# A change to a kernel

A Trainium2 kernel in raw Bass. Each change is traced through the code before it is run; then its result is given, and at the end why.

## The inputs

From the reference program:

~~~python
D_MODEL = 2048
BATCH = 1
SEQ = 256
DEPTH = 1
CTX_LEN = 256
GRID_W = 64
EPS = 1e-6
N_MOD = 6
CONV_DIM = 2048
CONV_WIDTH = 31
DN_HEADS = 16
DN_DK = 128
DN_DV = 128
DN_QK = DN_HEADS * DN_DK
DN_V = DN_HEADS * DN_DV
SHORT_CONV = 5
CHUNK = 64
PEER_HEADS = 8
PEER_KEYS = 128
PEER_EXPERTS = PEER_KEYS * PEER_KEYS
PEER_QDIM = 256
PEER_HALF = PEER_QDIM // 2
PEER_TOPK = 16
PEER_BLOCK = 128
COL_GLU = 2 * CONV_DIM
COL_QKV = 2 * DN_QK + DN_V
COL_Z = DN_V
COL_AB = 4 * DN_HEADS
COL_BR = 2 * D_MODEL
IN_COLS = COL_GLU + COL_QKV + COL_Z + COL_AB + COL_BR
BRANCH_WIDTH = 1024
N_BRANCH = 3
A_HEADS = 8
A_KEY = 128
A_VAL = BRANCH_WIDTH // A_HEADS
A_FDIM = A_HEADS * A_KEY
A_CHUNK = 64
B_HEADS = 8
B_HDIM = BRANCH_WIDTH // B_HEADS
B_CONV = 4
B_C = 8.0
C_HDIM = 64
C_HEADS = BRANCH_WIDTH // C_HDIM
C_GROUPS = 2
C_STATE = 128
C_CONV = 4
C_CHUNK = 128
C_CONV_DIM = BRANCH_WIDTH + 2 * C_GROUPS * C_STATE
IN_COLS_2 = sum(SPLITS)
_first_inputs = second_inputs
def setup_inputs(seed=0):
    out = dict(first_inputs(seed))
    for name, value in second_inputs(seed + 1).items():
        if name != "x":
            out[name + "_2"] = value
    return out
def setup_inputs(seed=0):
    import zlib
    import numpy as np
    out = dict(_drawn_inputs(seed))
    spreads = {}
    factors = {'conv_b': 3.73,
     'conv_ln_g': 2.973,
     'conv_ln_b': 5.666,
     'dn_norm_g': 3.004,
     'ssd_d_2': 28.961}
    for name, (base, spread) in spreads.items():
        noise = np.random.default_rng([zlib.crc32(name.encode()), seed]).standard_normal(out[name].shape)
        drawn = base * np.exp(spread * noise) if base else spread * noise
        out[name] = jnp.asarray(drawn.astype(out[name].dtype))
    for name, factor in factors.items():
        out[name] = (out[name] * factor).astype(out[name].dtype)
    return out
~~~

## The kernel

This version passes the check below. Parts that the changes do not touch are left out, as marked.

~~~python
import concourse.bass as bass
from concourse import mybir
from contextlib import ExitStack, contextmanager
P = 128
D = 2048
KT = D // P
L = 256
EPS = 1e-6
SLOTS = 4
HEADS = 16
SHORT = 5
WIDTH = 31
ROWW = 64
# ... lines 14 to 31 left out
def flat(ap):
    return ap.rearrange("p s c -> p (s c)")
# ... lines 34 to 37 left out
        self.k, self.first, self.pieces, self.sums, self.bank = k, first, pieces, sums, bank
# ... lines 39 to 73 left out
class Core:
# ... lines 75 to 77 left out
        sem = lambda name: ctx.enter_context(nc.semaphore(name))
        at = -(-nc.sbuf_base // 32) * 32
        self.arena = sb("arena", [P, 200, L])
# ... lines 81 to 85 left out
        self.ident, self.ones = self.cst[:, 0:P], self.cst[:, P:2 * P]
# ... lines 87 to 97 left out
        self.gsum, self.kdec, self.etot, self.negegc = (tables[:, m, :] for m in range(4))
# ... lines 99 to 105 left out
        self.inverse_out, self.rows_out, self.spilled = sem("inverse_blocks_out"), sem("decay_rows_out"), sem("spilled")
# ... lines 107 to 115 left out
    def sem(self, stage, name):
        self.stage_sems[stage].append(self.nc.alloc_semaphore(name))
        return self.stage_sems[stage][-1]
# ... lines 119 to 138 left out
    def t(self, slot, n):
        return self.arena[:, slot:slot + n, :]
# ... lines 141 to 211 left out
    both = k.silu_c[:].rearrange("p (b t) -> p t b", b=2)
# ... lines 213 to 216 left out
        sem = lambda n: k.sem(stage, f"first_{n}")
        cols_in, silu_done, step, kept, turned, own_step, own_read, mods, gains = (sem(n) for n in (
            "cols_in", "mod_silu", "mod_step", "mod_kept", "mod_turned", "mod_own_step", "mod_own_summed", "mods", "gains"))
# ... lines 220 to 488 left out
    src = k.t(64, 16).rearrange("p s (r w) -> p s r w", w=ROWW)
# ... lines 490 to 495 left out
        sem = lambda n: k.sem(stage, f"kv_{n}")
# ... lines 497 to 671 left out
        sem = lambda n: k.sem(stage, f"query_{n}")
# ... lines 673 to 826 left out
        sem = lambda n: k.sem(stage, f"conv_{n}")
        tile_ready, tile_kept, step, kept = (sem(n) for n in ("tile_ready", "tile_kept", "step", "kept"))
        tri_in, a_step, v_step, turned, cums, sign_set, rows_turned, rows_kept = (sem(n) for n in (
            "tri_in", "gate_act", "gate_dve", "turned", "cums", "sign_set", "rows_turned", "rows_kept"))
# ... lines 831 to 1088 left out
CHUNKS = 4
ROW_GAP = CHUNKS * 2 * P
BLOCK_GAP = 32 * ROW_GAP + 32
HEAD_GAP = 4 * BLOCK_GAP
ORDER = ((2, 3, 0, 1), (3, 2, 1, 0))
# ... lines 1094 to 1100 left out
def from_diagonal(pool, dst, src, use, done):
    for b in range(4):
        at = slice(32 * b, 32 * b + 32)
        ins = pool.tensor_copy(dst[at, :, at], src[at, use[b]])
    ins.then_inc(done, 1)
def off_diagonal5(pool, dst, mat, done):
    for d, b, c in ((0, 0, 1), (1, 1, 0), (0, 2, 3), (1, 3, 2)):
        rows, cols = slice(32 * b, 32 * b + 32), slice(32 * c, 32 * c + 32)
        ins = pool.tensor_copy(dst[rows, :, cols], mat[rows, d, :, cols])
    ins.then_inc(done, 1)
def off_diagonal6(pool, dst, mat, done):
    for b, d, cols in ((0, 0, slice(64, 128)), (1, 0, slice(64, 128)), (2, 1, slice(0, 64)), (3, 1, slice(0, 64))):
        rows = slice(32 * b, 32 * b + 32)
        ins = pool.tensor_copy(dst[rows, :, cols], mat[rows, d, :, cols])
    ins.then_inc(done, 1)
# ... lines 1116 to 1118 left out
def delta_prepare(k, w, slot_of, following3, scratch):
# ... lines 1120 to 1122 left out
    four_d = lambda slot: flat(k.t(slot, 4)).rearrange("p (d c t) -> p d c t", c=4, d=2)
    grow, e, m_ = ([four_d(at + 4 * b) for b in range(2)] for at in (144, 152, 64))
# ... lines 1125 to 1130 stand in the diff
    four = lambda b: k.ps[b][:].rearrange("p (c t) -> p c t", t=P)
    n5, n6, d5, r5, d6, r6 = (flat(k.t(144 + 2 * m, 2)).rearrange("p (c t) -> p c t", t=P) for m in range(6))
# ... lines 1133 to 1135 left out
    key = lambda h: flat(k.t(80 + 2 * h, 2)).rearrange("p (c t) -> p c t", t=P)
    query = lambda h: flat(k.t(160 + h, 1)).rearrange("p (c t) -> p c t", t=P)
    gsum4 = k.gsum.rearrange("p (c d h) -> p c d h", c=CHUNKS, d=2)
    percol = lambda ap, h, c, d: ap[:, 32 * c + 16 * d + h:32 * c + 16 * d + h + 1]
# ... lines 1140 to 1144 left out
    with k.part() as (stage, block):
        sem = lambda n: k.sem(stage, f"prep_{n}")
        sem2 = lambda n: [sem(f"{n}{b}") for b in range(2)]
        mask_in, diff_done, relu_done, e_done, eg_done, kk_ready, n_done, attn_done, qg_done, masked, zeroed = (
            sem(n) for n in ("mask_in", "diff_done", "relu_done", "decay_done", "row_exp_done", "kk_ready",
                             "matrix_done", "attn_done", "qg_done", "attn_masked", "blocks_zeroed"))
        grow_in, m_out, aq_out, blk_in = (sem2(n) for n in ("rows_in", "matrix_out", "attn_out", "blocks_in"))
        sub_step, sub_done = sem2("sub_step"), sem2("sub_done")
        late_zeroed = sem("late_zeroed")
        first_in, first_set = sem("first_head_in"), sem("first_head_set")
        @block.sync
        def _(sp):
            sp.wait_ge(k.rows_out, 16 * 8)
            def rows_in(h):
# ... lines 1159 to 1161 left out
                src = bass.AP(scratch["g"].tensor, h * ROW_GAP, [[0, P], [1, ROW_GAP]])
                sp.dma_start(grow[h % 2].rearrange("p d c t -> p (d c t)"), src).then_inc(grow_in[h % 2], 16)
            def blocks_in(n, chunks):
# ... lines 1165 to 1178 stand in the diff
            sp.dma_start(k.dt_raw[:], k.i["cst"][:, 256 + 14 * P:256 + 16 * P]).then_inc(mask_in, 16)
            rows_in(1)
            for j in range(tiles):
# ... lines 1182 to 1192 left out
                        sp.dma_start(scratch["aq"][h], aq[h % 2]).then_inc(aq_out[h % 2], 16)
                if j >= 2:
# ... lines 1195 to 1210 stand in the diff
                    for b in range(2):
                        sp.wait_ge(m_out[b], 16 * HEADS // 2)
                    sp.wait_ge(attn_done, HEADS)
                    sp.wait_ge(qg_done, HEADS)
                    sp.wait_ge(k.inverse_out, 32 * 2)
                    sp.dma_start(flat(k.t(FIRST_MAT, 4)), matrix_of(scratch["m"], 0)).then_inc(first_in, 16)
                    for m, dst in enumerate((first_turned, first_plain)):
# ... lines 1218 to 1255 left out
        def _(act):
# ... lines 1257 to 1288 left out
            def differences(h, d):
# ... lines 1290 to 1292 left out
                for c in range(CHUNKS):
                    ins = act.activation(e[h % 2][:, d, c, :], grow[h % 2][:, d, c, :], ACT.Relu,
# ... lines 1295 to 1297 left out
            def decays(h, d):
                act.wait_ge(relu_done, h + 1)
                for c in range(CHUNKS):
                    ins = act.activation(e[h % 2][:, d, c, :], e[h % 2][:, d, c, :], ACT.Exp,
# ... lines 1302 to 1324 left out
        @block.gpsimd
# ... lines 1326 to 1332 stand in the diff
                    at = bass.AP(x.tensor, x.offset + rows * 32 + cols,
                                 [list(x.ap[0]), [66 * half, pairs], [32, half], [1, half]])
                    pool.memset(at, 0.0)
# ... lines 1336 to 1342 stand in the diff
                    r, c = slice(t + 1, 32), slice(0, t)
                    p = prod[1][:, 0:(31 - t) * t].rearrange("p (i j) -> p i j", j=t)
                    if t > 1:
                        pool.wait_ge(sub_step[1], steps[0])
                    pool.tensor_tensor(p, v[:, r, t:t + 1].broadcast_to([P, 31 - t, t]),
                                       v[:, t:t + 1, c].broadcast_to([P, 31 - t, t]), ALU.mult).then_inc(sub_step[1], 1)
                    steps[0] += 1
# ... lines 1350 to 1357 stand in the diff
            clear(0)
            clear(1)
            substitute(1, 2)
            for b in range(2):
# ... lines 1362 to 1370 stand in the diff
            pool.wait_ge(first_in, 48)
            from_diagonal(pool, d5, first_plain, PLAIN, first_set)
            off_diagonal5(pool, n5, first_mat, first_set)
            from_diagonal(pool, r5, first_turned, TURNED, first_set)
            off_diagonal6(pool, n6, first_mat, first_set)
            from_diagonal(pool, d6, first_plain, PLAIN6, first_set)
            from_diagonal(pool, r6, first_turned, TURNED6, first_set)
        @block.vector
        def _(dve):
# ... lines 1380 to 1383 left out
            def differences(h):
                dve.wait_ge(grow_in[h % 2], 16 * (h // 2 + 1))
                if h >= 2:
                    dve.wait_ge(attn_done, h - 1)
                for d in range(2):
                    ins = dve.tensor_tensor(e[h % 2][:, d], gsum4[:, :, d, h:h + 1].broadcast_to([P, CHUNKS, P]),
                                            grow[h % 2][:, d], ALU.subtract)
                ins.then_inc(diff_done, 1)
# ... lines 1392 to 1399 left out
            def attention(h):
# ... lines 1401 to 1403 left out
                dve.tensor_tensor(wide(attn[h % 2]), qk, wide(e[h % 2][:, :, 0:2]), ALU.mult).then_inc(attn_done, 1)
                dve.tensor_tensor(wide(qg[h % 2]), wide(qg[h % 2]), q, ALU.mult).then_inc(qg_done, 1)
            def causal(h):
                if h == 0:
                    dve.wait_ge(mask_in, 16)
                dve.wait_ge(attn_done, h + 1)
# ... lines 1410 to 1418 stand in the diff
                        if t < 30:
                            dve.wait_ge(sub_step[0], steps[0])
                        dve.tensor_tensor(p, v[:, r, t:t + 1].broadcast_to([P, t, 31 - t]),
                                          v[:, t:t + 1, c].broadcast_to([P, t, 31 - t]), ALU.mult).then_inc(sub_step[0], 1)
                        steps[0] += 1
                        dve.wait_ge(sub_step[0], steps[0])
                        dve.tensor_tensor(v[:, r, c], v[:, r, c], p, ALU.add).then_inc(sub_step[0], 1)
                        steps[0] += 1
                        if t > 1:
                            yield
                    dve.wait_ge(sub_step[0], steps[0])
                    if n > 0:
                        dve.wait_ge(k.inverse_out, 96)
                    dve.tensor_copy(turned[0].rearrange("p (i j) -> p i j", j=32),
                                    v.rearrange("p i j -> p j i")).then_inc(sub_done[0], 1)
                    yield
            sub = substitute()
            left = [60]
            for i in range(halves):
                low(i // 2, i % 2)
                room = 3
# ... lines 1440 to 1442 left out
                for h in at_half(i, 4):
                    matrices(h)
                    room = 0
                for h in at_half(i, 5):
                    attention(h)
                    room = 0
# ... lines 1449 to 1456 stand in the diff
            for _ in range(left[0]):
# ... lines 1458 to 1460 left out
def delta_scan(k, y_slot, gate_slot, z_slot, hi_slot, lo_slot, scratch):
    nc = k.nc
    four = lambda ap: ap.rearrange("p (c t) -> p c t", t=P)
    both = lambda ap: ap.rearrange("p (d c t) -> p d c t", d=2, t=P)
    flat4 = lambda ap: ap.rearrange("p c t -> p (c t)")
    at = lambda slot, n: flat(k.t(slot, n))
# ... lines 1467 to 1476 stand in the diff
    vst = [four(at(180 + 2 * b, 2)) for b in range(2)]
    aq = [at(184 + 4 * b, 4) for b in range(2)]
    attn, qg = ([a[:, 512 * m:512 * m + 512].rearrange("p (d c t) -> p d c t", c=2, d=2) for a in aq] for m in range(2))
    pair = at(192, 2).rearrange("p (m d t) -> p m d t", m=2, d=2)
    state, vn = ([pair[:, m, d, :] for d in range(2)] for m in range(2))
    key = lambda h: four(flat(k.t(80 + 2 * h, 2)))
    bank = lambda b: four(k.ps[b][:])
    S, O = (0, 1), (2, 3)
    o = lambda h: k.t(lo_slot + h, 1)[:, 0, :]
    square, root = k.t(194, 1)[:, 0, :], k.t(195, 1)[:, 0, :]
    W0, W1, X5, T0, T1, Y5, Z5, X6, N, Z6 = range(10)
    sums = lambda h: k.ps[4 + (USES * (h + 1) + (N if h + 1 < HEADS else W0)) % 4][:, 0:L]
    def side(n, use):
        return bank(4 + (USES * n + use) % 4)
    def ahead(n, use):
        if n == 0 and use in (T0, T1):
            return bank(O[use - T0])
        return side(n - 1, use)
    col = lambda ap, h, d: ap.rearrange("p (c d h) -> p c d h", c=CHUNKS, d=2)[:, :, d, h:h + 1].broadcast_to([P, CHUNKS, P])
    percol = lambda ap, h, c, d: ap[:, 32 * c + 16 * d + h:32 * c + 16 * d + h + 1]
    quarter = lambda b: slice(32 * b, 32 * b + 32)
    LOW, HIGH = slice(0, 64), slice(64, 128)
    with k.part() as (stage, block):
        sem = lambda n: k.sem(stage, f"dn_{n}")
        sem2 = lambda n: [sem(f"{n}{d}") for d in range(2)]
        zeroed, mat_in, y_in = (sem(n) for n in ("invt_zeroed", "matrix_in", "y_in"))
# ... lines 1503 to 1516 stand in the diff
            def matrix_in(n):
# ... lines 1518 to 1521 left out
            def inverses_in(n):
# ... lines 1523 to 1525 left out
                for m, (dst, done) in enumerate(((turned, turned_in), (plain, plain_in))):
                    sp.dma_start(dst[n % 2].rearrange("p d c t -> p (d c) t"),
                                 compact_inverse(scratch["inv"], n, m)).then_inc(done[n % 2], 16)
            def values_in(n):
                if n >= 2:
                    sp.wait_ge(tr_ready, n - 1)
                sp.dma_start(flat4(vst[n % 2]), scratch["v"][:, 2 * n:2 * n + 2].rearrange("p s c -> p (s c)")).then_inc(v_in[n % 2], 16)
            def attention_in(n):
                if n >= 2:
                    sp.wait_ge(o_ready, n - 1)
# ... lines 1536 to 1552 left out
        def _(pool):
            pool.wait_ge(zeroed, 1)
            for b in range(4):
                ins = pool.tensor_copy(invt[0][quarter(b), :, :, quarter(b)], first_turned[quarter(b)])
            ins.then_inc(invt_set, 1)
            for n in range(1, HEADS):
                pool.wait_ge(plain_in[n % 2], 16 * ((n + 1) // 2))
                pool.wait_ge(x5_ready, n)
                from_diagonal(pool, d5, plain[n % 2], PLAIN, d5_set)
                pool.wait_ge(mat_in, 16 * n)
                off_diagonal5(pool, n5, mat, n5_set)
# ... lines 1564 to 1566 left out
                from_diagonal(pool, r5, turned[n % 2], TURNED, r5_set)
                if n < 2:
                    pool.wait_ge(zeroed, n + 1)
# ... lines 1570 to 1576 stand in the diff
                pool.wait_ge(x6_ready, n)
                off_diagonal6(pool, n6, mat, n6_set)
                from_diagonal(pool, d6, plain[n % 2], PLAIN6, d6_set)
                pool.wait_ge(z6_ready, n)
# ... lines 1581 to 1597 stand in the diff
            def level(out, lhs, rhs, ready):
                for c in range(CHUNKS):
                    mm = pe.matmul(out[:, c, :], lhs[:, c, :], rhs[:, c, :], start=True, stop=True)
                mm.then_inc(ready, 1)
            def x5_(n):
                if n >= 1:
                    pe.wait_ge(n5_set, n)
                if n >= 1:
                    pe.wait_ge(d5_set, n)
                if n >= 3:
                    pe.wait_ge(rooted, n - 2)
                elif n >= 1:
                    pe.wait_ge(vtok_done, n)
                level(ahead(n, X5), n5, d5, x5_ready)
            def y5_(n):
# ... lines 1613 to 1620 stand in the diff
                level(ahead(n, Z5), x5, r5, z5_ready)
            def x6_(n):
                if n >= 1:
                    pe.wait_ge(n6_set, n)
                if n >= 1:
                    pe.wait_ge(d6_set, n)
# ... lines 1627 to 1633 stand in the diff
                    pe.wait_ge(r6_set, n)
                pe.wait_ge(x6_kept, n + 1)
                pe.wait_ge(y5_kept, n + 1)
# ... lines 1637 to 1680 stand in the diff
                    pe.wait_ge(vn_done[d], 4 * h + s + 1)
# ... lines 1682 to 1693 stand in the diff
                    pe.wait_ge(vtok_done, h + 3)
                if h == HEADS - 1:
                    pe.wait_ge(rooted, h)
# ... lines 1697 to 1731 stand in the diff
            def vnew(h, s):
                for d in range(2):
                    act.wait_ge(new_ready[d], 4 * h + s + 1)
                    act.copy(vn[d], bank(S[d])[:, 1, :]).then_inc(vn_done[d], 1)
            def values(n):
                act.wait_ge(tr_ready, n + 1)
                if n >= 2:
                    for d in range(2):
                        act.wait_ge(new_ready[d], 4 * (n - 1))
                act.copy(vtok[n % 2], ahead(n, T1)).then_inc(vtok_done, 1)
            def x5_out(n):
# ... lines 1743 to 1745 left out
                act.copy(x5, ahead(n, X5)).then_inc(x5_kept, 1)
# ... lines 1747 to 1811 left out
        def _(dve):
            def scaled(n, dst, table, done):
                dve.wait_ge(tr_ready, n + 1)
                for d in range(2):
                    dve.tensor_tensor(dst[:, d], ahead(n, T0), col(table, n, d), ALU.mult).then_inc(done, 1)
            def y5_out(n):
# ... lines 1818 to 1820 left out
                y = ahead(n, Y5)
                dve.tensor_copy(d6[quarter(1), :, quarter(0)], y[quarter(1), :, quarter(0)])
                dve.tensor_copy(d6[quarter(2), :, quarter(3)], y[quarter(2), :, quarter(3)]).then_inc(y5_kept, 1)
            def z5_out(n):
# ... lines 1825 to 1828 left out
                z = ahead(n, Z5)
                for b in (1, 3):
                    dve.tensor_copy(invt[n % 2][quarter(b), 1, :, quarter(b - 1)], z[quarter(b), :, quarter(b - 1)])
                dve.tensor_copy(r6[quarter(1), :, quarter(0)], z[quarter(1), :, quarter(0)]).then_inc(z5_kept[1], 1)
# ... lines 1833 to 1848 stand in the diff
                    dve.wait_ge(snew_ready[d], 3 * h + s + 1)
                    if s == 0:
                        dve.tensor_copy(state[d], bank(S[d])[:, 2, :]).then_inc(s_done[d], 1)
                    else:
                        dve.wait_ge(s_done[d], 3 * h + s)
                        if s == 2:
                            dve.wait_ge(o_ready2[d], h + 1)
                        dve.scalar_tensor_tensor(out=state[d], in0=state[d], scalar=percol(k.etot, h, c, d),
                                                 in1=bank(S[d])[:, 2, :], op0=ALU.mult, op1=ALU.add).then_inc(s_done[d], 1)
            def outputs(h):
                dve.wait_ge(o_ready, h + 1)
                for c in range(2):
                    dve.tensor_copy(o(h)[:, c * P:(c + 1) * P], bank(O[c])[:, 0, :]).then_inc(o_kept, 1)
# ... lines 1862 to 1876 left out
            for b in range(2):
                dve.memset(invt[b].rearrange("p d c t -> p (d c t)"), 0.0).then_inc(zeroed, 1)
# ... lines 1879 to 1892 stand in the diff
                    scaled(n, ksc[n % 2], k.kdec, ksc_done)
# ... lines 1894 to 1905 stand in the diff
                    dve.tensor_tensor(k.staged(1, 0), k.raw(0)[:, 0:1024], k.staged(0, 0), ALU.subtract).then_inc(k.lo_done, 1)
# ... lines 1907 to 1910 left out
                if 1 <= h < 5:
# ... lines 1912 to 1914 left out
                    dve.tensor_tensor(k.t(y_slot + 4 * q, 4), k.t(y_slot + 4 * q, 4), k.t(gate_slot + 4 * q, 4),
                                      ALU.mult).then_inc(gated, 1)
# ... lines 1917 to 1919 left out
def output_stage(k, weights, o_hi, o_lo, br_slot, y_slot, x_slot, following3, x_saved):
# ... lines 1921 to 1929 left out
    with k.part() as (stage, block):
        sem = lambda n: k.sem(stage, f"outs_{n}")
        rooted15, inverted15, normed15, high15, low15 = (sem(n) for n in (
            "last_root", "last_root_inverted", "last_normed", "last_high", "last_low"))
        x_in, gated, merged, m_high, m_low, x_done, squared, spread, summed, root, inverted, row_ready, scaled, t_high, t_low = (
# ... lines 1935 to 2128 left out
def expert_input(k, u, pair_slot, q_slot, key_slot, score_slot, w_slot, acts_dram, v):
# ... lines 2130 to 2139 left out
    i1t, i2t, wt = row(192), row(193), row(194)
# ... lines 2141 to 2146 left out
    with k.part() as (stage, block):
        sem = lambda n: k.sem(stage, f"peer_{n}")
        scored, copied, step, tail, exp_done, turned, columns, hots, placed, hots_read, kept = (sem(n) for n in (
# ... lines 2150 to 2154 left out
        def _(sp):
            def load(t0, g, r):
                src = u[t0 + r] if isinstance(g, int) else u[bass.ds(g * SLOTS + (t0 + r), 1)].rearrange("a p n -> (a p) n")
# ... lines 2158 to 2491 left out
        added, x_in, kept, kept2, turned = (k.sem(stage, f"expert_{n}") for n in (
            "added", "x_in", "tokens0_kept", "tokens1_kept", "turned"))
# ... lines 2494 to 2499 left out
        both, ones_gains = k.norm_cols[:, 0:16], k.norm_cols[:, 16:48].rearrange("p (m c) -> p m c", c=2)
        total = lambda m: k.t(sum_slot + m, 1)[:, 0, :]
        scaled = lambda m: k.t(scaled_slot + m, 1)[:, 0, :]
# ... lines 2503 to 2686 left out
def dt_product(k, h_slot):
    H = 16
# ... lines 2689 to 2705 left out
F_AT, BX_AT, Q_AT, I_AT, XBC_AT, ZA_AT, BZ_AT, CZ_AT = 64, 72, 80, 88, 96, 108, 116, 124
# ... lines 2707 to 2710 left out
def mixers(k, w, following3, sum_slot, pair_slot, plain_slot, x_saved):
# ... lines 2712 to 2716 left out
    H, G, SH, W = 8, 2, 16, 4
# ... lines 2718 to 2723 left out
    vtok = flat(k.t(64, 8)).rearrange("p (t h c) -> p t h c", t=2, h=H)
# ... lines 2725 to 2728 left out
    key, q, qk = flat(k.t(keys, 8)), flat(k.t(Q_AT, 8)), flat(k.t(qks, 8))
# ... lines 2730 to 2762 left out
        sem = lambda n: k.sem(stage, f"mix_{n}")
# ... lines 2764 to 2767 left out
        rgw_in, lam_a, lam_v, rg_conv, gated, sig, rg_a, rg_x, rg_r, rg_th, rg_root, rg_u, rg_h, rg_out = (sem(n) for n in (
            "rg_weights_in", "lam_act", "lam_dve", "rg_conv", "rg_gates_ready", "rg_sigmoids", "rg_act", "rg_x", "rg_r",
            "rg_th", "rg_root", "rg_u", "rg_h", "rg_out"))
        masks_in, turned, vtok_done, diff_done, e_done, qk_done, scored, masked, summed, off_ready, off_done, o_ready, o_done = (
            sem(n) for n in ("masks_in", "turned", "vtok_done", "diff_done", "e_done", "qk_done", "scored", "masked",
                             "summed", "off_ready", "off_done", "o_ready", "o_done"))
# ... lines 2774 to 2780 left out
        n_act, n_dve, row_set, scaled, h_high, h_low, wdt_in, wdt_high, wdt_low, dt_ready, final_done, x_out = (sem(n) for n in (
            "norm_act", "norm_dve", "row_set", "norm_scaled", "h_high", "h_low", "wdt_in", "wdt_high", "wdt_low", "dt_ready",
            "final_done", "x_out"))
# ... lines 2784 to 3483 left out
        sem = lambda n: k.sem(stage, f"final_{n}")
        last_gates, x_in, gated, added, squared, prescaled, summed, root, inverted, row_ready, scaled, stored = (sem(n) for n in (
            "last_gates", "x_in", "gated", "added", "squared", "prescaled", "summed", "root", "inverted", "row_ready",
            "scaled", "stored"))
# ... lines 3488 to 3601 left out
def program(nc, inputs, out):
    with ExitStack() as ctx:
# ... lines 3604 to 3614 left out
        scratch = {n: nc.dram_tensor(f"delta_{n}", shape, F32).ap() for n, shape in (
# ... lines 3616 to 3728 left out
~~~

## The check

Each version is built for the chip and then run in the instruction-level simulator with its race detector on. The run must end, and the outputs must be finite and agree with the reference within bounds. A version can fail by a data race, a semaphore race, a deadlock, NaN or inf, wrong values, a read of memory that it has not written, or a refusal by the build. The simulator fills memory that was never written with NaN and refuses most reads of bytes that still belong to an earlier tile.

## Change 1, to the kernel above

~~~diff
--- before.py
+++ after.py
@@ -1125,6 +1125,7 @@
     aq = [flat(k.t(72 + 4 * b, 4)) for b in range(2)]
     attn, qg = ([a[:, 512 * m:512 * m + 512].rearrange("p (d c t) -> p d c t", c=2, d=2) for a in aq] for m in range(2))
     blk, turned = ([flat(k.t(at, 4)) for at in two] for two in ((180, 176), (184, 192)))
+    blk_of = lambda n: flat(k.t(156, 4)) if n == 2 else blk[n % 2]
     prod = [k.t(188 + b, 1)[:, 0, :] for b in range(2)]
     wide = lambda ap: ap.rearrange("p d c t -> p d (c t)")
     incl = k.dt_raw[:].rearrange("p (d t) -> p d t", d=2).unsqueeze(2).broadcast_to([P, 2, 2, P])
@@ -1165,14 +1166,16 @@
                 b, d = n // 2, n % 2
                 for m in range(2):
                     sp.wait_ge(m_out[m], 16 * 4 * (b + 1))
-                if n >= 2:
-                    sp.wait_ge(k.inverse_out, 32 if n == 3 else 64)
+                if n == 2:
+                    sp.wait_ge(attn_done, HEADS)
+                if n == 3:
+                    sp.wait_ge(k.inverse_out, 32)
                 for c in chunks:
-                    sp.dma_start(blk[n % 2][32 * c:32 * c + 32].rearrange("p (i j) -> p i j", j=32),
+                    sp.dma_start(blk_of(n)[32 * c:32 * c + 32].rearrange("p (i j) -> p i j", j=32),
                                  blocks_of(scratch["m"], b, d, c)).then_inc(blk_in[n % 2], 16)
             def inverse_out(n):
                 sp.wait_ge(sub_done[n % 2], n // 2 + 1)
-                for m, src in enumerate((blk[n % 2], turned[n % 2])):
+                for m, src in enumerate((blk_of(n), turned[n % 2])):
                     dst = bass.AP(scratch["inv"].tensor, (4 * m + n) * P * 1024, [[1024, P], [1, 1024]])
                     sp.dma_start(dst, src).then_inc(k.inverse_out, 16)
             rows_in(0)
@@ -1195,16 +1198,17 @@
                     sp.wait_ge(k.lo_done, 2 * (s + j - 2) + 2)
                     sp.dma_start(k.raw(j % 2), w[j]).then_inc(k.raw_loaded[j % 2], 16)
                 if 17 <= j < 21:
-                    blocks_in(1, [j - 17])
                     blocks_in(0, [j - 17])
+                if 19 <= j < 23:
+                    blocks_in(1, [j - 19])
+                if j in (33, 34):
+                    blocks_in(2, (2 * j - 66, 2 * j - 65))
                 if j == 33:
                     inverse_out(1)
-                if j in (34, 35):
-                    blocks_in(3, (2 * j - 68, 2 * j - 67))
-                if j == 36:
+                if j in (35, 36):
+                    blocks_in(3, (2 * j - 70, 2 * j - 69))
+                if j == 37:
                     inverse_out(0)
-                if j in (37, 38):
-                    blocks_in(2, (2 * j - 74, 2 * j - 73))
                 if j == 47:
                     inverse_out(3)
                 if j == 42:
@@ -1326,7 +1330,7 @@
         def _(pool):
             def clear(n):
                 pool.wait_ge(blk_in[n % 2], 64 * (n // 2 + 1))
-                x = blk[n % 2]
+                x = blk_of(n)
                 for half in (16, 8, 4, 2, 1):
                     pairs = 16 // half
                     rows, cols = (half, 0) if n % 2 == 0 else (0, half)
@@ -1336,7 +1340,7 @@
                 diag = bass.AP(x.tensor, x.offset, [list(x.ap[0]), [33, 32]])
                 pool.memset(diag, 1.0).then_inc(zeroed, 1)
             steps = [0]
-            def substitute(n, cleared, between=None):
+            def substitute(n, cleared):
                 v = blk[1].rearrange("p (i j) -> p i j", j=32)
                 pool.wait_ge(zeroed, cleared)
                 for t in range(1, 31):
@@ -1350,8 +1354,6 @@
                     pool.wait_ge(sub_step[1], steps[0])
                     pool.tensor_tensor(v[:, r, c], v[:, r, c], p, ALU.add).then_inc(sub_step[1], 1)
                     steps[0] += 1
-                    if t == between:
-                        clear(2)
                 pool.wait_ge(sub_step[1], steps[0])
                 pool.tensor_copy(turned[1].rearrange("p (i j) -> p i j", j=32),
                                  v.rearrange("p i j -> p j i")).then_inc(sub_done[1], 1)
@@ -1362,9 +1364,10 @@
                 pool.wait_ge(m_out[b], 16 * 8)
                 pool.wait_ge(attn_done, HEADS)
             pool.memset(flat(k.t(144, 8)), 0.0)
-            pool.memset(flat(k.t(152, 8)), 0.0).then_inc(late_zeroed, 1)
+            pool.memset(flat(k.t(152, 4)), 0.0).then_inc(late_zeroed, 1)
+            clear(2)
             clear(3)
-            substitute(3, 3, 10)
+            substitute(3, 4)
             pool.wait_ge(sub_done[1], 2)
             pool.wait_ge(late_zeroed, 1)
             pool.wait_ge(zeroed, 4)
@@ -1410,9 +1413,9 @@
                 dve.tensor_tensor(attn[h % 2], attn[h % 2], incl, ALU.mult).then_inc(masked, 1)
             steps = [0]
             def substitute():
-                v = blk[0].rearrange("p (i j) -> p i j", j=32)
                 for n in (0, 2):
-                    dve.wait_ge(zeroed, 4 if n else 1)
+                    v = blk_of(n).rearrange("p (i j) -> p i j", j=32)
+                    dve.wait_ge(zeroed, 3 if n else 1)
                     for t in range(30, 0, -1):
                         r, c = slice(0, t), slice(t + 1, 32)
                         p = prod[0][:, 0:t * (31 - t)].rearrange("p (i j) -> p i j", j=31 - t)
@@ -1449,8 +1452,8 @@
                 for h in at_half(i, 6):
                     causal(h)
                     room = 1
-                if 44 <= i < 72 or i >= 79:
-                    room = min(room, left[0] - 30 if i < 72 else 2)
+                if 44 <= i < 72 or i >= 74:
+                    room = min(room, left[0] - 30 if i < 72 else 1 + i % 2)
                     for _ in range(min(room, left[0])):
                         next(sub)
                         left[0] -= 1
@@ -1467,10 +1470,11 @@
     mat = both(at(16, 4))
     invt = [both(at(20 + 4 * b, 4)) for b in range(2)]
     ksc = [both(at(28 + 4 * b, 4)) for b in range(2)]
-    kneg, wt = both(at(36, 4)), both(at(40, 4))
+    rest = [at(36, 1)[:, P * d:P * d + P] for d in range(2)]
     plain, turned = ([at(44 + 2 * m + b, 1).rearrange("p (d c t) -> p d c t", d=2, t=32) for b in range(2)] for m in range(2))
     USES = 10
-    n5, n6, d5, r5, d6, r6, x5, x6 = (four(at(144 + 2 * m, 2)) for m in range(8))
+    n5, n6, d5, r5, d6, r6 = (four(at(144 + 2 * m, 2)) for m in range(6))
+    x5, x6 = four(at(40, 2)), four(at(42, 2))
     first_turned = k.t(FIRST_TURNED, 1).rearrange("p s (d c t) -> p (s d) c t", d=2, t=32)
     first_v = four(at(FIRST_V, 2))
     vtok = [four(at(176 + 2 * b, 2)) for b in range(2)]
@@ -1503,14 +1507,14 @@
         v_in, aq_in, plain_in, turned_in = (sem2(n) for n in ("v_in", "attn_in", "inverse_in", "inverse_turned_in"))
         n5_set, n6_set, d5_set, r5_set, d6_set, r6_set, invt_set = (sem(n) for n in (
             "n5_set", "n6_set", "d5_set", "r5_set", "d6_set", "r6_set", "invt_set"))
-        tr_ready, ksc_done, kneg_done, vtok_done, w_ready, o_ready, o_kept, gated = (sem(n) for n in (
-            "turned", "k_scaled", "k_negated", "v_kept", "w_ready", "o_ready", "o_kept", "gated"))
+        tr_ready, ksc_done, vtok_done, o_ready, o_kept, gated = (sem(n) for n in (
+            "turned", "k_scaled", "v_kept", "o_ready", "o_kept", "gated"))
         squared, summed, rooted, inverted, o_gated, normed, o_high, o_low = (sem(n) for n in (
             "o_squared", "o_summed", "o_root", "o_root_inverted", "o_gated", "o_normed", "o_high", "o_low"))
         o_ready2 = sem2("o_state_read")
         x5_ready, x5_kept, y5_ready, y5_kept, z5_ready, x6_ready, x6_kept, z6_ready = (sem(n) for n in (
             "x5_ready", "x5_kept", "y5_ready", "y5_kept", "z5_ready", "x6_ready", "x6_kept", "z6_ready"))
-        z5_kept, z6_kept, w_kept = (sem2(n) for n in ("z5_kept", "z6_kept", "w_kept"))
+        z5_kept, z6_kept, ks_ready, rest_done = (sem2(n) for n in ("z5_kept", "z6_kept", "keys_on_state", "values_less_state"))
         new_ready, vn_done, snew_ready, s_done = (sem2(n) for n in ("new_ready", "vn_done", "snew_ready", "s_done"))
         @block.sync
         def _(sp):
@@ -1570,7 +1574,6 @@
                 else:
                     for d in range(2):
                         pool.wait_ge(new_ready[d], 4 * (n - 1))
-                    pool.wait_ge(w_ready, n - 1)
                 for b in range(4):
                     ins = pool.tensor_copy(invt[n % 2][quarter(b), :, :, quarter(b)], turned[n % 2][quarter(b)])
                 ins.then_inc(invt_set, 1)
@@ -1581,17 +1584,17 @@
                 from_diagonal(pool, r6, turned[n % 2], TURNED6, r6_set)
         @block.tensor
         def _(pe):
-            def turn(n):
+            def turn_keys(n):
+                if n >= 1:
+                    for d in range(2):
+                        pe.wait_ge(z6_kept[d], n)
+                for c in range(CHUNKS):
+                    pe.transpose(ahead(n, T0)[:, c, :], key(n)[:, c, :], k.ident[:])
+            def turn_values(n):
                 if n == 0:
                     pe.wait_ge(k.first_v_in, 16)
                 else:
                     pe.wait_ge(v_in[n % 2], 16 * ((n + 1) // 2))
-                if n >= 1:
-                    for d in range(2):
-                        pe.wait_ge(z6_kept[d], n)
-                    pe.wait_ge(w_kept[0], n)
-                for c in range(CHUNKS):
-                    pe.transpose(ahead(n, T0)[:, c, :], key(n)[:, c, :], k.ident[:])
                 for c in range(CHUNKS):
                     mm = pe.transpose(ahead(n, T1)[:, c, :], (first_v if n == 0 else vst[n % 2])[:, c, :], k.ident[:])
                 mm.then_inc(tr_ready, 1)
@@ -1613,8 +1616,6 @@
                 if n >= 1:
                     pe.wait_ge(r5_set, n)
                 pe.wait_ge(x5_kept, n + 1)
-                if n >= 1:
-                    pe.wait_ge(w_kept[1], n)
                 level(ahead(n, Y5), r5, x5, y5_ready)
             def z5_(n):
                 pe.wait_ge(x5_kept, n + 1)
@@ -1627,7 +1628,6 @@
                 pe.wait_ge(y5_kept, n + 1)
                 if n >= 1:
                     pe.wait_ge(ksc_done, 2 * (n + 1))
-                    pe.wait_ge(kneg_done, 2 * (n + 1))
                 level(ahead(n, X6), n6, d6, x6_ready)
             def z6_(n):
                 if n >= 1:
@@ -1637,44 +1637,33 @@
                 for d in range(2):
                     pe.wait_ge(z5_kept[d], n + 1)
                 level(ahead(n, Z6), x6, r6, z6_ready)
-            def w_(h):
-                pe.wait_ge(x6_kept, h + 1)
-                if h == 0:
-                    pe.wait_ge(ksc_done, 2)
-                    pe.wait_ge(kneg_done, 2)
+            def on_state(h, s):
                 for d in range(2):
-                    for c in ORDER[d][1:]:
-                        mm = pe.matmul(side(h, W0 + d)[:, c, :], kneg[:, d, c, :], invt[h % 2][:, d, c, :], start=True,
-                                       stop=True)
-                mm.then_inc(w_ready, 1)
+                    c = ORDER[d][s]
+                    pe.wait_ge(s_done[d], 3 * h + s)
+                    pe.matmul(bank(S[d])[:, 0, :], key(h)[:, c, :], state[d], start=True, stop=True).then_inc(ks_ready[d], 1)
+            def queries(h, s):
+                if s == 2:
+                    pe.wait_ge(aq_in[h % 2], 16 * (h // 2 + 1))
+                    if h > 0:
+                        pe.wait_ge(o_kept, 2 * h)
+                for d in range(2):
+                    c = ORDER[d][s]
+                    mm = pe.matmul(bank(O[c])[:, 0, :], state[d], qg[h % 2][:, d, c, :], start=(s == 2), stop=False)
+                    if s == 2:
+                        mm.then_inc(o_ready2[d], 1)
             def new(h, s):
                 if s == 0:
                     pe.wait_ge(invt_set, h + 1)
                     pe.wait_ge(vtok_done, h + 1)
                     for d in range(2):
                         pe.wait_ge(z6_kept[d], h + 1)
-                if s == 1:
-                    for d in range(2):
-                        pe.wait_ge(w_kept[d], h + 1)
-                if s == 2:
-                    pe.wait_ge(aq_in[h % 2], 16 * (h // 2 + 1))
-                    if h > 0:
-                        pe.wait_ge(o_kept, 2 * h)
                 for d in range(2):
                     c = ORDER[d][s]
                     if s > 0:
-                        pe.wait_ge(s_done[d], 3 * h + s)
-                    mm = pe.matmul(bank(S[d])[:, 1, :], invt[h % 2][:, d, c, :], vtok[h % 2][:, c, :], start=True,
-                                   stop=(s == 0))
-                    if s > 0:
-                        mm = pe.matmul(bank(S[d])[:, 1, :], wt[:, d, c, :], state[d], start=False, stop=True)
-                    mm.then_inc(new_ready[d], 1)
-                if s >= 2:
-                    for d in range(2):
-                        c = ORDER[d][s]
-                        mm = pe.matmul(bank(O[c])[:, 0, :], state[d], qg[h % 2][:, d, c, :], start=(s == 2), stop=False)
-                        if s == 2:
-                            mm.then_inc(o_ready2[d], 1)
+                        pe.wait_ge(rest_done[d], 3 * h + s)
+                    pe.matmul(bank(S[d])[:, 1, :], invt[h % 2][:, d, c, :], rest[d] if s > 0 else vtok[h % 2][:, c, :],
+                              start=True, stop=True).then_inc(new_ready[d], 1)
             def old(h, s):
                 for d in range(2):
                     c = ORDER[d][s]
@@ -1682,12 +1671,12 @@
                     if s < 3:
                         pe.matmul(bank(S[d])[:, 2, :], ksc[h % 2][:, d, c, :], vn[d], start=True,
                                   stop=True).then_inc(snew_ready[d], 1)
-                if s >= 2:
-                    for d in range(2):
-                        c = ORDER[d][s]
-                        mm = pe.matmul(bank(O[c])[:, 0, :], vn[d], attn[h % 2][:, d, c, :], start=False, stop=(s == 3))
-                    if s == 3:
-                        mm.then_inc(o_ready, 1)
+            def within(h, s):
+                for d in range(2):
+                    c = ORDER[d][s]
+                    mm = pe.matmul(bank(O[c])[:, 0, :], vn[d], attn[h % 2][:, d, c, :], start=False, stop=(s == 3))
+                if s == 3:
+                    mm.then_inc(o_ready, 1)
             def norm_sums(h):
                 pe.wait_ge(squared, h + 1)
                 if h + 2 < HEADS:
@@ -1697,35 +1686,46 @@
                 pe.matmul(sums(h), k.ones[:], square, start=True, stop=True).then_inc(summed, 1)
             x5_(0)
             y5_(0)
-            turn(0)
+            turn_keys(0)
+            turn_values(0)
             z5_(0)
             x6_(0)
             z6_(0)
             for h in range(HEADS):
                 after = h + 1 < HEADS
                 new(h, 0)
-                w_(h)
+                if after:
+                    x5_(h + 1)
+                if h == 0:
+                    pe.wait_ge(ksc_done, 2)
                 old(h, 0)
                 if after:
-                    x5_(h + 1)
+                    turn_keys(h + 1)
+                on_state(h, 1)
+                if after:
+                    turn_values(h + 1)
                 new(h, 1)
                 if after:
-                    turn(h + 1)
+                    y5_(h + 1)
                 old(h, 1)
                 if after:
-                    y5_(h + 1)
+                    z5_(h + 1)
+                on_state(h, 2)
+                queries(h, 2)
                 new(h, 2)
                 if after:
-                    z5_(h + 1)
+                    x6_(h + 1)
                 old(h, 2)
-                if after:
-                    x6_(h + 1)
+                within(h, 2)
                 if h > 0:
                     norm_sums(h - 1)
+                on_state(h, 3)
+                queries(h, 3)
                 new(h, 3)
                 if after:
                     z6_(h + 1)
                 old(h, 3)
+                within(h, 3)
             norm_sums(HEADS - 1)
         @block.scalar
         def _(act):
@@ -1833,16 +1833,12 @@
             def z6_out(n):
                 dve.wait_ge(z6_ready, n + 1)
                 dve.tensor_copy(invt[n % 2][HIGH, 1, :, LOW], ahead(n, Z6)[HIGH, :, LOW]).then_inc(z6_kept[1], 1)
-            def w_kept_(h):
-                dve.wait_ge(w_ready, h + 1)
+            def less_state(h, s):
                 for d in range(2):
-                    src = side(h, W0 + d)
-                    if d == 1:
-                        ins = dve.tensor_copy(wt[:, d, 0:3, :], src[:, 0:3, :])
-                    else:
-                        dve.tensor_copy(wt[:, d, 3, :], src[:, 3, :])
-                        ins = dve.tensor_copy(wt[:, d, 0:2, :], src[:, 0:2, :])
-                    ins.then_inc(w_kept[d], 1)
+                    c = ORDER[d][s]
+                    dve.wait_ge(ks_ready[d], 3 * h + s)
+                    dve.scalar_tensor_tensor(out=rest[d], in0=bank(S[d])[:, 0, :], scalar=percol(k.negegc, h, c, d),
+                                             in1=vtok[h % 2][:, c, :], op0=ALU.mult, op1=ALU.add).then_inc(rest_done[d], 1)
             def new_state(h, s):
                 for d in range(2):
                     c = ORDER[d][s]
@@ -1879,14 +1875,13 @@
             y5_out(0)
             z5_out(0)
             z6_out(0)
-            scaled(0, kneg, k.negegc, kneg_done)
             scaled(0, ksc[0], k.kdec, ksc_done)
             for h in range(HEADS):
                 n = h + 1
-                w_kept_(h)
                 new_state(h, 0)
                 if h > 1:
                     normalize(h - 2)
+                less_state(h, 1)
                 if h > 0:
                     gate(h - 1)
                 if n < HEADS:
@@ -1894,12 +1889,14 @@
                 new_state(h, 1)
                 if n < HEADS:
                     y5_out(n)
-                    scaled(n, kneg, k.negegc, kneg_done)
+                less_state(h, 2)
                 if h > 1:
                     low(h - 2)
                 new_state(h, 2)
                 if n < HEADS:
                     z5_out(n)
+                less_state(h, 3)
+                if n < HEADS:
                     z6_out(n)
                 else:
                     dve.wait_ge(k.hi_done, 2 * k.raws + 1)
~~~

### Trace

1. Hunks in order.
   - Prep: `blk_of(2)` names slots 156–159, and block DMAs move (n=0 at j=17–20, n=1 at 19–22, n=2 at 33–34, n=3 at 35–36). `inverse_out(0)` moves to j=37.
   - Pool: the late memset shrinks to 152–155, and `clear(2)` runs before `clear(3)`. DVE waits `zeroed` 3 for n=2 and paces from i=74.
   - Scan: `kneg`, `wt` and the W matmuls go. `rest` is at slot 36, x5/x6 at 40–43. `turn` is split, and `on_state`, `queries`, `within` and `less_state` are new. The PE and DVE orders change.

2. Does block set 2 overwrite live data? `e` starts at 152 with 4 slots per buffer, so 156–159 is `e[1]`. Its last readers are the matrices and `attention(h)`. `blocks_in(2)` waits `m_out` 128 on both buffers and `attn_done` 16, so head 15 is finished. The shortened memset stops at 155, clear of the incoming DMA. d6 and r6 occupy 152–155 and are still zeroed.

3. Can `blk_in[0]` be met by the wrong increments? Pool's `clear(0)` waits 64, and n=2 adds another 64. SP issues n=2 only after attn_done 16. DVE meets `zeroed` 1 at i=46, and that follows Pool's wait. `m_out` for heads 0–7 at j=17 and 0–15 at j=33 suggests about four halves per head, placing attention(15) near i=65, after 46. The increment is therefore ordered after the first wait. `clear(2)` waits 128 = 64+64, with chunks (0,1) and (2,3).

4. Does SP stall at j=33? w[33] is loaded before the blocks, so DVE may run through i=67, which covers attention(15) at the inferred pace. The head-15 matrix store must have been issued by j=33. Head 7 was stored by j=17, and eight heads at two tiles each give 33. The storing lines are left out, so this is not proved.

5. Substitution counts. `zeroed` goes 1, 2, 3, 4 for clears 0, 1, 2, 3. DVE's 3 means clear(2); Pool's `substitute(3, 4)` means clear(3). `blocks_in(3)` waits `inverse_out` 32, and only inverse_out(1) has been issued, so slot 176 is free. n=2 no longer uses slot 180.

6. DVE's last n=2 step waits `inverse_out` 96, which needs inverse_out(3) at j=47. Loading w[47] needs the low of i=91. Steps from i=74 go 1,2,1,2, so 30 steps take 20 halves and end at i=93. The old pace of 2 from i=79 also ended at 93. By then low 91 is done, and Pool's part needs nothing from the blocked DVE step. No cycle.

7. Arithmetic. Formerly wt = knegᵀ·invt and new = invtᵀ·v + wtᵀ·state. Now `on_state` gives key·state as [token, value], `less_state` gives negegc·that + vtok, and `new` multiplies by invt. `percol` index 32c+16d+h matches the (c d h) layout of `col`. Chunk s=0 has no prior state and uses vtok. The values agree.

8. Bank S[d] sequence: `new` writes region 1, ACT copies it (vn_done), `old` writes region 2, DVE reads it (s_done), `on_state` writes region 0, DVE reads it (rest_done), then the next `new`. Each PE write waits for the preceding reader. Counts: s_done 3h+s, ks_ready 3h+s, rest_done 3h+s. For h=0, s=1: 1, 1, 1. For h=15, s=3: 48, 48, 48. At the next head's s=0 the last reads were already covered by PE's waits. `less_state` has one PSUM tensor input, which is legal for VectorE.

9. Bank O: queries(2) starts both banks (c=0 for d0, c=1 for d1), then within(2), queries(3), within(3). Only the first write in each bank has start. It waits `o_kept` 2h. At h=0 the T0/T1 readers in those banks are covered by `ksc_done` 2 and `vtok_done` 1.

10. Side banks with W uses gone, in indexes modulo 4.
    - T1(n) at 10h+4 now follows Z5(h) at 10h−4; `z6_(h)` already waited both z5_kept.
    - Y5 at 10h+5 follows X6(h) at 10h−3; `z6_` waited x6_kept.
    - T0 at 10h+3 follows Z6(h); z6_kept is waited.
    - X5 at 10h+2 follows the norm at 10h−2; `rooted` n−2 is waited. For n=2 it follows T1(1), covered by vtok_done 2.
    - X6 follows T0 (ksc_done), Z5 follows X5 (x5_kept), Z6 follows Y5 (y5_kept), N follows T1 (vtok_done).
    - The last sum at index 160 follows 148 and waits rooted 15.

11. SBUF reuse. `rest[d]` is rewritten after ks_ready of the next `on_state`, and the Trainium skill says matmuls complete in program order, so the previous `new` has read it. vtok gained a DVE reader. `values(n)` waits new_ready 4(n−1), whose last `new` waited rest_done, so less_state(n−2,3) is finished. Removing Pool's w_ready wait leaves invt readers covered by the same new_ready. vn survives through `within`, because the next `new` is later on PE. state is overwritten only after snew_ready from a later PE matmul, and at s=2 also after o_ready2.

12. Could PE and DVE wait on each other? For middle head h:
    - new0, x5, old0 release new_state 0.
    - turn_keys needs z6_kept from the previous iteration, then on_state1 releases less_state 1; turn_values releases ksc.
    - new1, y5, old1 release new_state 1 and y5_out; z5 and on_state2 release less_state 2.
    - x6 before old2 needs y5_kept and ksc_done 2(h+2), both issued on DVE before new_state 2.
    - less_state 3 releases new3 and z6, and z5_out precedes it. Every edge points forward. For h=15 less_state 3 still runs outside the conditional.

13. The ACT order is left out. The old PE placed x5 before new1, so x5's `rooted` wait must be served before vnew(h,1). vnew(h,0) can run, since new0 precedes x5. x5_out may stand either side of vnew1, because new1 precedes y5. x6 and z5 have the same freedom.

14. x5/x6 moved to unzeroed slots. `act.copy(x5, ahead(n, X5))` writes x5 whole; the x6 copy is left out, as is any late DMA on 40–43. The keys at 80+2h are now read through head h rather than h−1; outputs of head h are written after o_ready, but other writers of those slots are not printed.

15. Weighing: no printed line fails. The riskiest new access is the n=2 load over `e[1]`, closed by `sp.wait_ge(attn_done, HEADS)`. In the scan it is `less_state` in bank S[d], closed by ks_ready and rest_done. Residual risk lies in the hidden x6 copy and the hidden matrix stores. The version is expected to pass.

Verdict before the run: it passes the check (chance of passing: 79 in 100).

### Result

The version passed the check. It also gave the right result on a Trainium2 chip.

## Why change 1 passed

A near version failed with a data race:

~~~text
RaceCondition: Single-core race (core 0)
WRITE(arena) without proper synchronization with prior op READ(arena) that updates inverse_blocks_out to 112, but this WRITE only waited on inverse_blocks_out >= 96. The prior op is SDMA packets on HWDGE queue of SP (qSPDynamicHW) engines 0,1,2,3,4,5,6,7,8,9,10,11,12,13,14,15 (#321 on engine 0).
Prior Instruction I-8899 :  SP DMACopy wait:S[prep_sub_done0]>=2 out=[dt.float32@delta_inv_set+262144:[[1024, 128], [1, 1024]]] in=[dt.float32@arena_set+39936:[[51200, 128], [1, 1024]]] queue=qSPDynamicHW mode=Copy oob_is_err=True cce_op=AluOpType.bypass single_packet=False ant_dge_precooked=True  update:S[inverse_blocks_out]+=16
[cut]
~~~

From that version to this one (the hunks that bear on the fault; 13 others are left out):

~~~diff
--- before.py
+++ after.py
@@ -1471,8 +1471,9 @@
     invt = [both(at(20 + 4 * b, 4)) for b in range(2)]
     ksc = [both(at(28 + 4 * b, 4)) for b in range(2)]
-    kneg, wt = both(at(36, 4)), both(at(40, 4))
+    rest = [at(36, 1)[:, P * d:P * d + P] for d in range(2)]
     plain, turned = ([at(44 + 2 * m + b, 1).rearrange("p (d c t) -> p d c t", d=2, t=32) for b in range(2)] for m in range(2))
     USES = 10
-    n5, n6, d5, r5, d6, r6, x5, x6 = (four(at(144 + 2 * m, 2)) for m in range(8))
+    n5, n6, d5, r5, d6, r6 = (four(at(144 + 2 * m, 2)) for m in range(6))
+    x5, x6 = four(at(40, 2)), four(at(42, 2))
     first_turned = k.t(FIRST_TURNED, 1).rearrange("p s (d c t) -> p (s d) c t", d=2, t=32)
     first_v = four(at(FIRST_V, 2))
@@ -1657,26 +1659,10 @@
                     for d in range(2):
                         pe.wait_ge(z6_kept[d], h + 1)
-                if s == 1:
-                    for d in range(2):
-                        pe.wait_ge(w_kept[d], h + 1)
-                if s == 2:
-                    pe.wait_ge(aq_in[h % 2], 16 * (h // 2 + 1))
-                    if h > 0:
-                        pe.wait_ge(o_kept, 2 * h)
                 for d in range(2):
                     c = ORDER[d][s]
                     if s > 0:
-                        pe.wait_ge(s_done[d], 3 * h + s)
-                    mm = pe.matmul(bank(S[d])[:, 1, :], invt[h % 2][:, d, c, :], vtok[h % 2][:, c, :], start=True,
-                                   stop=(s == 0))
-                    if s > 0:
-                        mm = pe.matmul(bank(S[d])[:, 1, :], wt[:, d, c, :], state[d], start=False, stop=True)
-                    mm.then_inc(new_ready[d], 1)
-                if s >= 2:
-                    for d in range(2):
-                        c = ORDER[d][s]
-                        mm = pe.matmul(bank(O[c])[:, 0, :], state[d], qg[h % 2][:, d, c, :], start=(s == 2), stop=False)
-                        if s == 2:
-                            mm.then_inc(o_ready2[d], 1)
+                        pe.wait_ge(rest_done[d], 3 * h + s)
+                    pe.matmul(bank(S[d])[:, 1, :], invt[h % 2][:, d, c, :], rest[d] if s > 0 else vtok[h % 2][:, c, :],
+                              start=True, stop=True).then_inc(new_ready[d], 1)
             def old(h, s):
                 for d in range(2):
@@ -1837,14 +1834,10 @@
                 dve.wait_ge(z6_ready, n + 1)
                 dve.tensor_copy(invt[n % 2][HIGH, 1, :, LOW], ahead(n, Z6)[HIGH, :, LOW]).then_inc(z6_kept[1], 1)
-            def w_kept_(h):
-                dve.wait_ge(w_ready, h + 1)
+            def less_state(h, s):
                 for d in range(2):
-                    src = side(h, W0 + d)
-                    if d == 1:
-                        ins = dve.tensor_copy(wt[:, d, 0:3, :], src[:, 0:3, :])
-                    else:
-                        dve.tensor_copy(wt[:, d, 3, :], src[:, 3, :])
-                        ins = dve.tensor_copy(wt[:, d, 0:2, :], src[:, 0:2, :])
-                    ins.then_inc(w_kept[d], 1)
+                    c = ORDER[d][s]
+                    dve.wait_ge(ks_ready[d], 3 * h + s)
+                    dve.scalar_tensor_tensor(out=rest[d], in0=bank(S[d])[:, 0, :], scalar=percol(k.negegc, h, c, d),
+                                             in1=vtok[h % 2][:, c, :], op0=ALU.mult, op1=ALU.add).then_inc(rest_done[d], 1)
             def new_state(h, s):
                 for d in range(2):
~~~

Change 1 moves the third block set to slots 156–159, so `inverse_out(2)` now stores from there. The old scan layout, `four(at(144 + 2 * m, 2)) for m in range(8)`, puts x5 at 156–157 and x6 at 158–159. The near version kept that layout.

Its message fits. The read starts at 39936 = 156·256, and the destination offset 262144 = 2·128·1024 is n=2, m=0. The wait is `prep_sub_done0` ≥ 2. The stores for 1, 0 and 3 bring `inverse_blocks_out` to 96, and this one makes 112. A writer that knows only 96 may overwrite bytes the DMA still reads. The message is cut before naming it; likely it is ACT's x5 copy, its 96 coming through DVE's `dve.wait_ge(k.inverse_out, 96)`.

The line that keeps this version right is `x5, x6 = four(at(40, 2)), four(at(42, 2))`. Slots 40–43 held `wt`, whose writer `w_kept_` and reader in `new` are both gone. In the kernel before the change, `inverse_out(2)` read `blk[0]` at slot 180, so x5 at 156 met no such read.

The rule comes from the message and the DMA page: a DMA's source is free once its full increment has been waited for.

The trace in hindsight. The forecast was right. The deciding place was passed over, however: step 2 cleared slots 156–159 only against `e[1]` and the memset. Step 14 noted "x5/x6 moved to unzeroed slots" without asking why they left 156–159, where `inverse_out(2)` may still be reading. Step 15 named other accesses as riskiest.

Steps 3 and 4 rested on an inferred pace of about four halves per head. Steps 13 and 14 left the ACT order, the x6 copy and other writers of 40–43 and of the key slots to omitted lines. The clean run settles those doubts for this program, and the correct chip result agrees. Recounted, step 6 (20 halves from 74 end at 93) and step 10 (160 after 148) hold.

To carry over. When a buffer that a DMA stores from moves to new slots, list every later tenant of those slots, including the next stage's, and check that its first write is ordered after that store, for instance by a wait for its full count, or has moved elsewhere.
